# A change to a kernel

A Trainium2 kernel in Tile. Each change is traced through the code before it is run; then its result is given, and at the end why.

## The inputs

From the reference program:

~~~python
D_MODEL = 2048
BATCH = 1
SEQ = 512
DEPTH = 2
N_MIXERS = 2
NORM_EPS = 1e-6
ATT_HEADS = 16
ATT_HEAD_DIM = 128
ATT_WIDTH = ATT_HEADS * ATT_HEAD_DIM
IDX_HEADS = 16
IDX_HEAD_DIM = 64
TOPK_MAX = 256
Q_BLOCK = 128
A_IN = 4 * ATT_WIDTH + IDX_HEADS * IDX_HEAD_DIM + IDX_HEAD_DIM + IDX_HEADS
REL_BUCKETS = 32
REL_MAX_DIST = 128
SSM_EXPAND = 2
SSM_INNER = SSM_EXPAND * D_MODEL
SSM_HEAD_DIM = 64
SSM_HEADS = SSM_INNER // SSM_HEAD_DIM
SSM_GROUPS = 8
SSM_STATE = 128
SSM_CONV = 4
SSM_CHUNK = 128
SSM_CONV_CH = SSM_INNER + 2 * SSM_GROUPS * SSM_STATE
B_IN = SSM_INNER + SSM_CONV_CH + SSM_HEADS
N_A_LAYERS = (DEPTH + N_MIXERS - 1) // N_MIXERS
N_B_LAYERS = DEPTH // N_MIXERS
kernel_name = "hybrid_dsa_ssd_interleaved"
_drawn_inputs = setup_inputs
def setup_inputs(seed: int = 0) -> dict:
    key = jax.random.key(seed)
    ks = jax.random.split(key, 16)
    f32 = jnp.float32
    x = jax.random.normal(ks[0], (BATCH, SEQ, D_MODEL), f32)
    norm_w = 1.0 + 0.02 * jax.random.normal(ks[1], (DEPTH, D_MODEL), f32)
    a_w_in = jax.random.normal(ks[2], (N_A_LAYERS, D_MODEL, A_IN), f32) * D_MODEL ** -0.5
    a_w_out = jax.random.normal(ks[3], (N_A_LAYERS, ATT_WIDTH, D_MODEL), f32) * ATT_WIDTH ** -0.5
    rel_bias = 0.5 * jax.random.normal(ks[4], (REL_BUCKETS, ATT_HEADS), f32)
    b_w_in = jax.random.normal(ks[5], (N_B_LAYERS, D_MODEL, B_IN), f32) * D_MODEL ** -0.5
    b_conv_w = jax.random.normal(ks[6], (N_B_LAYERS, SSM_CONV, SSM_CONV_CH), f32) * SSM_CONV ** -0.5
    b_conv_b = 0.01 * jax.random.normal(ks[7], (N_B_LAYERS, SSM_CONV_CH), f32)
    dt0 = jnp.exp(jax.random.uniform(ks[8], (N_B_LAYERS, SSM_HEADS), f32,
                                     math.log(1e-3), math.log(1e-1)))
    b_dt_bias = dt0 + jnp.log(-jnp.expm1(-dt0))
    b_a_log = jnp.log(jax.random.uniform(ks[9], (N_B_LAYERS, SSM_HEADS), f32, 1.0, 16.0))
    b_d = 1.0 + 0.1 * jax.random.normal(ks[10], (N_B_LAYERS, SSM_HEADS), f32)
    b_norm_w = 1.0 + 0.02 * jax.random.normal(ks[11], (N_B_LAYERS, SSM_INNER), f32)
    b_w_out = jax.random.normal(ks[12], (N_B_LAYERS, SSM_INNER, D_MODEL), f32) * SSM_INNER ** -0.5
    final_norm_w = 1.0 + 0.02 * jax.random.normal(ks[13], (D_MODEL,), f32)
    return {"x": x, "norm_w": norm_w, "a_w_in": a_w_in, "a_w_out": a_w_out, "rel_bias": rel_bias,
            "b_w_in": b_w_in, "b_conv_w": b_conv_w, "b_conv_b": b_conv_b, "b_dt_bias": b_dt_bias,
            "b_a_log": b_a_log, "b_d": b_d, "b_norm_w": b_norm_w, "b_w_out": b_w_out,
            "final_norm_w": final_norm_w}
def setup_inputs(seed=0):
    import zlib
    import numpy as np
    out = dict(_drawn_inputs(seed))
    spreads = {}
    factors = {'b_conv_b': 5.589, 'b_norm_w': 4.043, 'final_norm_w': 2.774}
    for name, (base, spread) in spreads.items():
        noise = np.random.default_rng([zlib.crc32(name.encode()), seed]).standard_normal(out[name].shape)
        drawn = base * np.exp(spread * noise) if base else spread * noise
        out[name] = __import__('jax').numpy.asarray(drawn.astype(out[name].dtype))
    for name, factor in factors.items():
        out[name] = (out[name] * factor).astype(out[name].dtype)
    return out
~~~

## The kernel

This version passes the check below. Parts that the changes do not touch are left out, as marked.

~~~python
import math
from contextlib import ExitStack
import numpy as np
import concourse.bass as bass
import concourse.tile as tile
from concourse import mybir
from concourse._compat import with_exitstack
F32 = mybir.dt.float32
F32R = mybir.dt.float32r
AF = mybir.ActivationFunctionType
ALU = mybir.AluOpType
AX = mybir.AxisListType.X
P = 128
S = 512
D = 2048
KD = D // P
NB = S // P
HA = 16
HI = 64
TOPK = 128
EPS = 1e-6
INNER = 4096
KI = INNER // P
HB = 64
G = 8
STATE = 128
LEAD = 3
HOP = 2
WARM = 10
NEG = -1e30
FILL = -1e37
GONE = -3e38
C_NW0, C_NW1, C_FW, C_BNW, C_CW, C_CB, C_D = 0, 16, 32, 48, 80, 272, 320
NCOLS = 352
# ... lines 35 to 51 left out
):
    nc = tc.nc
    ve, sc, te, gp, sy = nc.vector, nc.scalar, nc.tensor, nc.gpsimd, nc.sync
    const = ctx.enter_context(tc.tile_pool(name="const", bufs=1))
    raw_pool = ctx.enter_context(tc.tile_pool(name="raw", bufs=3))
    slots = ctx.enter_context(tc.tile_pool(name="slots", bufs=86))
    small = ctx.enter_context(tc.tile_pool(name="small", bufs=24))
    banks = ctx.enter_context(tc.tile_pool(name="banks", bufs=4, space=bass.MemoryType.PSUM))
    dram = ctx.enter_context(tc.tile_pool(name="dram", bufs=1, space=bass.MemoryType.DRAM))
    ctx.enter_context(tc.manual_schedule())
    def T(name, dt=F32):
        return slots.tile([P, S], dt, tag="u", name=name)
    def SM(name, n=4):
        return small.tile([P, 4], F32, tag="sm", name=name)[:, :n]
    def PS(name):
        return banks.tile([P, S], F32, tag="s", name=name)
    def PS2(name):
        return late_banks[0].tile([P, 2, S], F32, tag="y", name=name)
    early_banks = [ExitStack()]
    early_banks.append(early_banks[0].enter_context(
        tc.tile_pool(name="banks_a", bufs=4, space=bass.MemoryType.PSUM)))
    late_banks = []
    def PSA(name):
        return early_banks[1].tile([P, S], F32, tag="a", name=name)
    def change_banks():
        early_banks[0].close()
        late_banks.append(ctx.enter_context(tc.tile_pool(name="banks_b", bufs=2, space=bass.MemoryType.PSUM)))
    def f(ap):
        return ap.bitcast(F32)
    def mul(out, a, b):
        ve.tensor_tensor(out=out, in0=a, in1=b, op=ALU.mult)
    def add(out, a, b):
        ve.tensor_tensor(out=out, in0=a, in1=b, op=ALU.add)
    def sub(out, a, b):
        ve.tensor_tensor(out=out, in0=a, in1=b, op=ALU.subtract)
    def split(hi, lo, src):
        sc.copy(out=hi, in_=src)
        yield HOP
        sub(lo, src, f(hi))
    def split_scaled(name, src, col):
        hi, lo = T(name + "h", F32R), T(name + "l", F32R)
        sc.activation(out=hi, in_=src, func=AF.Copy, scale=col)
        yield HOP
        ve.scalar_tensor_tensor(out=lo, in0=src, scalar=col, in1=f(hi), op0=ALU.mult, op1=ALU.subtract)
        return hi, lo
    ones = const.tile([P, P], F32, name="ones")
    ve.memset(ones, 1.0)
    warm = PS("warm")
    for _ in range(WARM):
        te.matmul(warm[:, :P], ones, ones, start=True, stop=True)
    def keep_warm(n):
        w = PS("warm")
        for _ in range(n):
            te.matmul(w[:, :P], ones, ones, start=True, stop=True)
    cols = const.tile([P, NCOLS], F32, name="cols")
    heads = const.tile([HB, 2], F32, name="heads")
    nw0 = const.tile([P, KD], F32, name="nw0")
    sy.dma_start(out=nw0, in_=cols_in[:, C_NW0:C_NW1])
    def cols_load():
        sy.dma_start(out=cols, in_=cols_in)
    def scale_cols():
        ve.tensor_scalar(out=cols[:, C_CW:C_D], in0=cols[:, C_CW:C_D], scalar1=0.5, scalar2=None, op0=ALU.mult)
    def col(base, k):
        if base == C_NW0:
            return nw0[:, k : k + 1]
        return cols[:, base + k : base + k + 1]
    ident = const.tile([P, P], F32, name="ident")
    tri = const.tile([P, P], F32, name="tri")
    cmax = const.tile([P, P], F32, name="cmax")
    m0 = const.tile([P, P], F32, name="m0")
    ve.memset(cmax, 3e38)
    ve.memset(m0, 0.0)
    gp.affine_select(out=ident, in_=ones, pattern=[[1, P]], compare_op=ALU.is_equal, fill=0.0,
                     base=0, channel_multiplier=-1)
    gp.affine_select(out=tri, in_=ones, pattern=[[1, P]], compare_op=ALU.is_ge, fill=0.0,
                     base=0, channel_multiplier=-1)
    gp.affine_select(out=cmax, in_=cmax, pattern=[[-1, P]], compare_op=ALU.is_ge, fill=FILL,
                     base=0, channel_multiplier=1)
    gp.affine_select(out=m0, in_=m0, pattern=[[-1, P]], compare_op=ALU.is_ge, fill=NEG,
                     base=0, channel_multiplier=1)
    rbc = const.tile([P, S], F32, name="rbc")
    rcol = const.tile([P, 4], F32, name="rcol")
    sc.copy(out=rcol, in_=ones[:, :4])
    qscale = const.tile([P, 4], F32, name="qscale")
    iwc = const.tile([P, NB, HA], F32, name="iwc")
    dt_tok = const.tile([P, NB, HB], F32, name="dt_tok")
    aloc = const.tile([P, NB, HB], F32, name="aloc")
    dtd = const.tile([P, 2, HB], F32, name="dtd")
    negA = const.tile([HB, 1], F32, name="negA")
    threads = []
    now = [0]
    def spawn(gen, delay=1):
        threads.append([now[0] + delay, gen])
    def run(gen):
        if gen is not None:
            spawn(gen, 0)
            step_threads()
    def step_threads():
        for th in list(threads):
            while th[0] <= now[0]:
                try:
                    th[0] = now[0] + max(next(th[1]) or 1, 1)
                except StopIteration:
                    threads.remove(th)
                    break
    class Dense:
        def __init__(self, src, ncol, nk, operand, evac, t0=0, t1=S, packed=False, early=None,
                     order=None, keep=(), given=None, bank=None):
            self.bank = bank
            self.order = list(order or range(nk // 4))
            self.keep, self.given = keep, given
            self.src, self.ncol, self.nk, self.operand, self.evac = src, ncol, nk, operand, evac
            self.t0, self.t1, self.packed, self.early = t0, t1, packed, early
            self.raw = {}
            self.w = {}
        def load(self, c, eng=sy):
            r = raw_pool.tile([P, 16 * P], F32, tag="raw", name="raw")
            src = self.src if self.nk == 16 else self.src[c]
            eng.dma_start(out=r[:, : 16 * self.ncol], in_=src.rearrange("p k j -> p (k j)"))
            n = 4 * self.ncol
            for u in range(4):
                self.raw[4 * c + u] = r[:, u * n : (u + 1) * n]
        def split_hi(self, u):
            n = 4 * self.ncol
            if self.given and u in self.given.keep:
                return
            if self.packed:
                w = T("wp", F32R).rearrange("p (k j) -> p k j", k=4)
                self.w[u] = [w[:, :, : self.ncol], w[:, :, self.ncol : 2 * self.ncol], w[:, :, : 2 * self.ncol]]
            else:
                self.w[u] = [T(nm, F32R)[:, :n].rearrange("p (k j) -> p k j", k=4) for nm in ("wh", "wl")]
            sc.copy(out=self.w[u][0], in_=self.raw[u].rearrange("p (k j) -> p k j", k=4))
        def split_lo(self, u):
            if self.given and u in self.given.keep:
                return
            hi, lo = self.w[u][:2]
            sub(lo, self.raw.pop(u).rearrange("p (k j) -> p k j", k=4), f(hi))
        def mm(self, u, kk):
            first = u == self.order[0] and kk == 0
            if first:
                self.acc = self.bank() if self.bank else PS("acc")
            ts, m = slice(self.t0, self.t1), self.ncol
            out = self.acc[:, : self.t1 - self.t0]
            held = self.given.w if self.given and u in self.given.keep else self.w
            w = [a[:, kk] for a in held[u]]
            k = 4 * u + kk
            xh, xl = self.operand(k)
            last = u == self.order[-1] and kk == 3
            if self.packed:
                te.matmul(out[: 2 * m], w[2], xh[:, ts], start=first, stop=last, skip_group_check=True)
                te.matmul(out[:m], w[0], xl[:, ts], start=False, stop=last, skip_group_check=True)
            else:
                te.matmul(out[:m], w[0], xh[:, ts], start=first, stop=False)
                te.matmul(out[:m], w[0], xl[:, ts], start=False, stop=False)
                te.matmul(out[:m], w[1], xh[:, ts], start=False, stop=last)
            if kk == 3 and u not in self.keep:
                del held[u]
            if last:
                run(self.evac(out if self.packed else out[:m]))
    class TokenMajor:
        given, early = None, None
        def __init__(self, src, operand, evac):
            self.src, self.operand, self.evac, self.nk = src, operand, evac, 64
            self.raw, self.w = {}, {}
        def load(self, c, eng=sy):
            r = raw_pool.tile([P, 16 * P], F32, tag="raw", name="raw")
            eng.dma_start(out=r, in_=self.src[c].rearrange("p k j -> p (k j)"))
            for u in range(4):
                self.raw[4 * c + u] = r[:, u * S : (u + 1) * S]
        def split_hi(self, u):
            self.w[u] = [T("wh", F32R), T("wl", F32R)]
            sc.copy(out=self.w[u][0], in_=self.raw[u])
        def split_lo(self, u):
            sub(self.w[u][1], self.raw.pop(u), f(self.w[u][0]))
        def mm(self, u, b):
            if u == 0 and b == 0:
                self.acc = [PSA("vacc") for _ in range(NB)]
            wh, wl = self.w[u]
            xh, xl = self.operand(u)
            bs, out = slice(b * P, (b + 1) * P), self.acc[b]
            te.matmul(out, xh[:, bs], wh, start=u == 0, stop=False)
            te.matmul(out, xh[:, bs], wl, start=False, stop=False)
            te.matmul(out, xl[:, bs], wh, start=False, stop=u == 15)
            if b == NB - 1:
                del self.w[u]
            if u == 15:
                run(self.evac(out, b))
    class FourTiles:
        given, early, nk = None, True, 64
        def __init__(self, src, evacs, t0):
            self.src, self.evacs, self.t0 = src, evacs, t0
            self.raw, self.w = {}, {}
        def load(self, k):
            load_x(k)
            if k < 4:
                self.raw[k] = T("rawu").rearrange("p (t j) -> p t j", t=4)
                sy.dma_start(out=self.raw[k], in_=self.src[:4, :, k].rearrange("t p j -> p t j"))
            elif k % 4 == 0:
                r = raw_pool.tile([P, 16 * P], F32, tag="raw", name="raw").rearrange("p (t k j) -> p t k j", t=4, k=4)
                sy.dma_start(out=r, in_=self.src[:4, :, k : k + 4].rearrange("t p k j -> p t k j"))
                for i in range(4):
                    self.raw[k + i] = r[:, :, i]
        def split_hi(self, k):
            self.x = prep_x(k)
            next(self.x)
            self.w[k] = [T("wh", F32R), T("wl", F32R)]
            sc.copy(out=self.cut(self.w[k][0]), in_=self.raw[k])
        def split_lo(self, k):
            for _ in self.x:
                pass
            hi, lo = self.w[k]
            sub(self.cut(lo), self.raw.pop(k), f(self.cut(hi)))
        def cut(self, w):
            return w.rearrange("p (t j) -> p t j", t=4)
        def mm(self, k, t):
            if k == 0 and t == 0:
                self.acc = [PSA("acc4")[:, : S - self.t0] for _ in range(4)]
            wh, wl = [a[:, t * P : (t + 1) * P] for a in self.w[k]]
            xh, xl = [a[:, self.t0 :] for a in xhl[k]]
            te.matmul(self.acc[t], wh, xh, start=k == 0, stop=False)
            te.matmul(self.acc[t], wh, xl, start=False, stop=False)
            te.matmul(self.acc[t], wl, xh, start=False, stop=k == KD - 1)
            if t == 3:
                del self.w[k]
            if k == KD - 1:
                run(self.evacs[t](self.acc[t]))
    tiles = []
    units = []
    hooks = {}
    def dense(src, ncol, nk, operand, evac, **kw):
        d = Dense(src, ncol, nk, operand, evac, **kw)
        tiles.append(d)
        if d.early is None:
            for u in d.order:
                units.append((d, u))
        return d
    def at_unit(idx, fn):
        hooks.setdefault(idx, []).append(fn)
    def rms_chain(acc, count, want_cols, done):
        ss = PS("ss")
        for b in range(NB):
            te.matmul(ss[:, b : b + 1], acc[:, b * P : (b + 1) * P], ones[:, 0:1], start=True, stop=True)
        r = yield from rsqrt_cols(ss[:, :4], count)
        yield 4
        bc = PS("bc")
        for b in range(NB):
            te.matmul(bc[:, b * P : (b + 1) * P], r[:, b : b + 1].to_broadcast([P, P]), ident,
                      start=True, stop=True)
        ve.tensor_copy(out=rbc, in_=bc)
        if want_cols:
            ve.tensor_copy(out=rcol, in_=r)
        if done:
            done()
    def rsqrt_cols(ss, count):
        n = ss.shape[1]
        v, r, t = SM("v", n), SM("r", n), SM("t", n)
        ve.tensor_scalar(out=v, in0=ss, scalar1=1.0 / count, scalar2=EPS, op0=ALU.mult, op1=ALU.add)
        sc.activation(out=t, in_=v, func=AF.Sqrt)
        yield HOP
        ve.reciprocal(out=r, in_=t)
        mul(t, r, r)
        ve.scalar_tensor_tensor(out=t, in0=t, scalar=-0.5, in1=v, op0=ALU.mult, op1=ALU.mult)
        ve.scalar_tensor_tensor(out=r, in0=t, scalar=1.5, in1=r, op0=ALU.add, op1=ALU.mult)
        return r
    class SquareSum:
        def __init__(self):
            self.acc = None
        def push(self, x):
            q = T("sq")
            sc.activation(out=q, in_=x, func=AF.Square)
            yield HOP
            if self.acc is None:
                self.acc = q
            else:
                add(self.acc, self.acc, q)
    xf, xhl = {}, {}
    def load_x(k):
        xf[k] = T("x")
        sy.dma_start(out=xf[k], in_=xT[k])
    def prep_x(k):
        xhl[k] = yield from split_scaled("x", xf[k], col(C_NW0, k))
    opA = lambda k: xhl[k]
    sum0 = SquareSum()
    def square_x():
        for k in range(KD):
            yield from sum0.push(xf.pop(k))
            yield 1
        yield 4
        yield from rms_chain(sum0.acc, D, True, after_rms0)
    def after_rms0():
        ve.tensor_scalar(out=qscale, in0=rcol, scalar1=P ** -0.5, scalar2=None, op0=ALU.mult)
    bias_scr = dram.tile([HA, P * 385], F32, name="bias_scr")
    def bias_setup():
        rel, oh = T("rel"), T("oh")
        sy.dma_start(out=rel[:32, :HA], in_=rel_in)
        sy.dma_start(out=oh[:32, :384], in_=onehot_in)
        yield 16
        r = PS("r")
        te.matmul(r[:HA, :384], rel[:32, :HA], oh[:32, :384], start=True, stop=True)
        rs, c0 = T("rs"), SM("c0", 1)
        ve.tensor_copy(out=c0[:HA], in_=r[:HA, 0:1])
        ve.tensor_scalar(out=rs[:HA, :384], in0=r[:HA, :384], scalar1=c0[:HA], scalar2=None, op0=ALU.subtract)
        dst = bias_scr.rearrange("h (p m) -> h p m", m=385)[:, :, 0:384]
        for g in range(4):
            sy.dma_start(out=dst[:, 32 * g : 32 * g + 32], in_=rs[:HA, None, :384].to_broadcast([HA, 32, 384]))
            yield 24
    def bias_load(h):
        b = T("bias")
        src = bias_scr[h : h + 1, 127 : 127 + P * 384]
        src = src.rearrange("o (p m) -> (o p) m", m=384)[:, 0:256]
        sy.dma_start(out=b[:, :256], in_=src)
        return b[:, :256]
    iqhl = {}
    ikhl = []
    score = {}
    sel = {}
    def evac_iq(t):
        def go(ps):
            a, b = T("iqa", F32R), T("iqb", F32R)
            for q, h, l in ((a, slice(0, HI), slice(HI, P)), (b, slice(HI, P), slice(0, HI))):
                sc.copy(out=q[h, :384], in_=ps[h])
                yield HOP
                sub(q[l, :384], ps[h], f(q[h, :384]))
            iqhl[t] = (a, b)
        return go
    def evac_idx(ps):
        ik, iw = T("ik"), T("iw")
        mul(ik[:HI], ps[:HI], rbc[:HI])
        mul(iw[HI : HI + HA], ps[HI : HI + HA], rbc[HI : HI + HA])
        hi, la, lb = T("ikh", F32R), T("ikla", F32R), T("iklb", F32R)
        ve.memset(f(la[HI:]), 0.0)
        ve.memset(f(lb[:HI]), 0.0)
        yield 1
        yield from split(hi[:HI], la[:HI], ik[:HI])
        sy.dma_start(out=f(hi[HI:]), in_=f(hi[:HI]))
        sy.dma_start(out=f(lb[HI:]), in_=f(la[:HI]))
        ikhl.extend([hi, la, lb])
        spawn(index_thread(iw), 14)
    def index_thread(iw):
        pt = PS("iwt")
        for b in range(NB):
            te.transpose(pt[:, b * HA : (b + 1) * HA], iw[HI : HI + HA, b * P : (b + 1) * P],
                         ident[HI : HI + HA, HI : HI + HA])
        ve.tensor_tensor(out=iwc, in0=pt[:, : NB * HA].rearrange("p (b h) -> p b h", h=HA),
                         in1=rcol[:, :, None].to_broadcast([P, NB, HA]), op=ALU.mult)
        ve.tensor_scalar(out=iwc, in0=iwc, scalar1=(HA * HI) ** -0.5, scalar2=None, op0=ALU.mult)
        yield 1
        hi, *los = ikhl
        for i in range(1, NB):
            w = (i + 1) * P
            s = T("score")
            score[i] = s
            for h in range(HA):
                q = iqhl[h // 2][h % 2]
                qs = slice((i - 1) * P, i * P)
                ps = PS("dots") if h % 3 == 2 else PSA("dots")
                te.matmul(ps[:, :w], q[:, qs], hi[:, :w], start=True, stop=False)
                te.matmul(ps[:, :w], q[:, qs], los[h % 2][:, :w], start=False, stop=True)
# ... lines 410 to 424 left out
    def topk_thread(i, w):
        s = score.pop(i)
        for r in range(TOPK // 8):
            m8 = small.tile([P, 8], F32, tag="m8", name="m8")
            ve.max(out=m8, in_=s[:, :w])
            ve.match_replace(out=s[:, :w], in_to_replace=m8, in_values=s[:, :w], imm_value=GONE)
            yield i + 1
        ve.tensor_scalar(out=s[:, :w], in0=s[:, :w], scalar1=-2e38, scalar2=NEG, op0=ALU.is_gt, op1=ALU.mult)
        sel[i] = s
    silu_g, o_wait, og, oghl = {}, {}, {}, {}
    qhl, khl, vhl, bias_t = {}, {}, {}, {}
    def silu_from(ps, out):
        zr, t = T("zr"), T("th")
        ve.scalar_tensor_tensor(out=zr, in0=ps, scalar=0.5, in1=rbc, op0=ALU.mult, op1=ALU.mult)
        yield 1
        sc.activation(out=t, in_=zr, func=AF.Tanh)
        yield HOP
        ve.scalar_tensor_tensor(out=out, in0=t, scalar=1.0, in1=zr, op0=ALU.add, op1=ALU.mult)
    def evac_g(h):
        def go(ps):
            s = T("silug")
            yield from silu_from(ps, s)
            if h in o_wait:
                o = o_wait.pop(h)
                mul(o, o, s)
                og[h] = o
            else:
                silu_g[h] = s
        return go
    def evac_q(h):
        def go(ps):
            hi, lo = T("qh", F32R), T("ql", F32R)
            bias_t[h] = bias_load(h)
            yield from split(hi, lo, ps)
            qhl[h] = (hi, lo)
        return go
    def evac_k(h):
        def go(ps):
            kf, hi, lo = T("kf"), T("kh", F32R), T("kl", F32R)
            mul(kf, ps, rbc)
            yield 1
            yield from split(hi, lo, kf)
            k0 = T("k0", F32R)[:, : 2 * P]
            yield 1
            yield from split(k0[:, :P], k0[:, P:], kf[:, :P])
            khl[h] = (hi, lo, k0)
            spawn(head_thread(h), 3)
        return go
    def evac_v(grp):
        def go(ps, b):
            hi, lo = T("vh", F32R), T("vl", F32R)
            vhl[grp, b] = (hi, lo)
            sc.activation(out=hi, in_=ps, func=AF.Copy, scale=rcol[:, b : b + 1])
            yield HOP
            ve.scalar_tensor_tensor(out=lo, in0=ps, scalar=rcol[:, b : b + 1], in1=f(hi), op0=ALU.mult,
                                    op1=ALU.subtract)
        return go
    def head_thread(h):
# ... lines 483 to 485 left out
        la, lb, lc = T("la"), T("lb"), T("lc")
        prob = {3: la, 0: lb[:, :P], 2: lb[:, P:], 1: lc[:, : 2 * P]}
        for grp in ((3,), (2,), (1, 0)):
            ps = PS("sps")
            for i in grp:
                w = (i + 1) * P
                o = ps[:, :w]
                qs = slice(i * P, w)
                if i == 0:
                    te.matmul(ps[:, 256:], qh[:, qs], k0, start=False, stop=False, skip_group_check=True)
                    te.matmul(ps[:, 256 : 256 + P], ql[:, qs], k0[:, :P], start=False, stop=True, skip_group_check=True)
                    continue
                te.matmul(o, qh[:, qs], kh[:, :w], start=True, stop=False)
                te.matmul(o, qh[:, qs], kl[:, :w], start=False, stop=False)
                te.matmul(o, ql[:, qs], kh[:, :w], start=False, stop=True)
            yield 2
            for i in grp:
                w = (i + 1) * P
                o = ps[:, :w] if i else ps[:, 256 : 256 + P]
                l = prob[i]
                nm, sm = SM("nm", 1), SM("sm", 1)
                ve.scalar_tensor_tensor(out=l[:, :w], in0=o, scalar=qscale[:, i : i + 1],
                                        in1=(sel[i][:, :w] if i else m0), op0=ALU.mult, op1=ALU.add)
                if i == 0:
                    ve.scalar_tensor_tensor(out=l[:, :P], in0=ps[:, 256 + P :], scalar=qscale[:, :1], in1=l[:, :P],
                                            op0=ALU.mult, op1=ALU.add)
                if i:
                    add(l[:, w - 2 * P : w], l[:, w - 2 * P : w], bias)
                else:
                    add(l[:, :P], l[:, :P], bias[:, P:])
                yield 1
                ve.tensor_reduce(out=nm, in_=l[:, :w], op=ALU.max, axis=AX, negate=True)
                yield 1
                sc.activation(out=l[:, :w], in_=l[:, :w], func=AF.Exp, bias=nm, accum_out=sm)
                yield HOP
                ve.reciprocal(out=sm, in_=sm)
                ve.tensor_scalar(out=l[:, :w], in0=l[:, :w], scalar1=sm, scalar2=None, op0=ALU.mult)
            yield 1
        yield 2
        pt = {}
        for grp in ((2, 3), (1,), (0,)):
            ps = PS("ptp")
            n = 0
            hi, lo = T("pth", F32R), T("ptl", F32R)
            for j in grp:
                for i in range(j, NB):
                    te.transpose(ps[:, n + (i - j) * P : n + (i - j + 1) * P],
                                 prob[i][:, j * P : (j + 1) * P], ident)
                w = (NB - j) * P
                pt[j] = (hi[:, n : n + w], lo[:, n : n + w])
                n += w
            yield 2
            if 3 in grp:
                pt[3] = hi[:, 2 * P :]
                sc.copy(out=hi[:, :n], in_=ps[:, :n])
                yield HOP
                sub(lo[:, : 2 * P], ps[:, : 2 * P], f(hi[:, : 2 * P]))
                sub(hi[:, n:], ps[:, 2 * P : n], f(hi[:, 2 * P : n]))
            else:
                yield from split(hi[:, :n], lo[:, :n], ps[:, :n])
            yield 1
        yield 3
        o, o3 = PS("av"), PS("av3")
        for j in range(NB):
            hs = slice((h % 4) * P, (h % 4 + 1) * P)
            vh, vl = vhl[h // 4, j]
            if j == NB - 1:
                te.matmul(o3[:, : 2 * P], vh[:, hs], pt[j], start=True, stop=False)
                te.matmul(o3[:, :P], vl[:, hs], pt[j][:, :P], start=False, stop=True)
                if h % 4 == 3:
                    del vhl[h // 4, j]
                break
            ph, pl = pt[j]
            te.matmul(o[:, j * P :], vh[:, hs], ph, start=j == 0, stop=False, skip_group_check=True)
            te.matmul(o[:, j * P :], vh[:, hs], pl, start=False, stop=False, skip_group_check=True)
            te.matmul(o[:, j * P :], vl[:, hs], ph, start=False, stop=j == NB - 2, skip_group_check=True)
            if h % 4 == 3:
                del vhl[h // 4, j]
        res = T("og")
        yield 2
        t3 = T("t3")[:, : 2 * P]
        sc.copy(out=t3, in_=o3[:, : 2 * P])
        yield HOP
        add(t3[:, :P], t3[:, :P], t3[:, P:])
        add(o[:, 3 * P :], o[:, 3 * P :], t3[:, :P])
        if h in silu_g:
            mul(res, o, silu_g.pop(h))
            og[h] = res
        else:
            sc.copy(out=res, in_=o)
            o_wait[h] = res
    def og_convert_thread():
        for h in range(HA):
            while h not in og:
                yield 1
            x = og.pop(h)
            hi, lo = T("ogh", F32R), T("ogl", F32R)
            yield from split(hi, lo, x)
            oghl[h] = (hi, lo)
        sel.clear()
    x1_scr = dram.tile([KD, P, S], F32, name="x1_scr")
    xres, x1hl = {}, {}
    sum1 = SquareSum()
    def res_load(src, j):
        xres[j] = T("xres")
        sy.dma_start(out=xres[j], in_=src[j])
    def evac_oa(j):
        def go(ps):
            x1 = xres.pop(j)
            add(x1, x1, ps)
            sy.dma_start(out=x1_scr[j], in_=x1)
            if j + 2 < KD:
                res_load(xT, j + 2)
            if j < KD - 1:
                yield 1
            x1hl[j] = yield from split_scaled("x1", x1, col(C_NW1, j))
            yield from sum1.push(x1)
            if j == KD - 1:
# ... lines 604 to 606 left out
    r_scr = dram.tile([HB, 768], F32, name="r_scr")
    dt_ready = [False]
    def evac_dt(ps):
        H = slice(0, HB)
        v, v2 = T("dtv")[H], T("dtl")[H]
        sc.copy(out=v2, in_=ps[HB:])
# ... lines 613 to 616 left out
        ve.tensor_scalar(out=v, in0=v, scalar1=heads[:, 0:1], scalar2=None, op0=ALU.add)
        a, u, z, w, pz = T("a")[H], T("uu")[H], T("z")[H], T("w")[H], T("pz")[H]
        yield 1
        sc.activation(out=a, in_=v, func=AF.Abs)
        yield 1
        sc.activation(out=u, in_=a, func=AF.Exp, scale=-1.0)
        yield HOP
        ve.tensor_scalar(out=z, in0=u, scalar1=2.0, scalar2=None, op0=ALU.add)
# ... lines 625 to 631 left out
        ve.tensor_scalar(out=pz, in0=w, scalar1=1.0 / 15, scalar2=1.0 / 13, op0=ALU.mult, op1=ALU.add)
# ... lines 633 to 637 left out
        ve.tensor_scalar(out=v, in0=v, scalar1=0.0, scalar2=None, op0=ALU.max)
        yield 3
        dt = T("dt")[H]
        ve.scalar_tensor_tensor(out=dt, in0=pz, scalar=2.0, in1=v, op0=ALU.mult, op1=ALU.add)
        sc.activation(out=negA, in_=heads[:, 1:2], func=AF.Exp)
        yield HOP
        ve.tensor_scalar(out=negA, in0=negA, scalar1=-1.0, scalar2=None, op0=ALU.mult)
        ad, one = a, u
        ve.tensor_scalar(out=ad, in0=dt, scalar1=negA, scalar2=None, op0=ALU.mult)
# ... lines 647 to 657 left out
        for o, src in ((0, r0[:, : 2 * P]), (256, r2[:, : 2 * P]), (512, r1[:, :P]), (640, r3[:, :P])):
            sy.dma_start(out=r_scr[:, o : o + src.shape[1]], in_=src)
        yield 8
        pt = PS("dtp")
# ... lines 662 to 665 left out
        ve.tensor_copy(out=dt_tok, in_=pt[:, :256].rearrange("p (c h) -> p c h", h=HB))
        ve.tensor_copy(out=aloc, in_=pt[:, 256:].rearrange("p (c h) -> p c h", h=HB))
# ... lines 668 to 672 left out
        ve.tensor_tensor(out=dtd, in0=end[:, : 2 * HB].rearrange("p (c h) -> p c h", h=HB), in1=aloc[:, :2],
                         op=ALU.subtract)
        yield 1
        sc.activation(out=dtd, in_=dtd, func=AF.Exp)
        yield HOP
        ve.tensor_tensor(out=dtd, in0=dtd, in1=dt_tok[:, :2], op=ALU.mult)
# ... lines 679 to 686 left out
        sc.activation(out=hh, in_=rw, func=AF.Identity, scale=col(C_CW, 4 * ct + 3), bias=col(C_CB, ct))
# ... lines 688 to 693 left out
        sc.activation(out=t, in_=hh, func=AF.Tanh)
        yield HOP
        ve.scalar_tensor_tensor(out=out, in0=t, scalar=1.0, in1=hh, op0=ALU.add, op1=ALU.mult)
# ... lines 697 to 731 left out
        cut = lambda a: a.rearrange("p (e l) -> p e l", l=P)
        tri2 = tri[:, None, :].to_broadcast([P, 2, P])
        ve.tensor_tensor(out=cut(cba)[:, 0:4:2], in0=cut(pa)[:, 0:4:2], in1=tri2, op=ALU.mult)
        sc.copy(out=cut(cba)[:, 1:4:2], in_=cut(pa)[:, 1:4:2])
        cbl = T("cbl")
        sc.copy(out=cut(cbl)[:, :2], in_=cut(pb)[:, 1:4:2])
        yield 2
        add(cut(cbl)[:, :2], cut(cbl)[:, :2], cut(pb)[:, 0:4:2])
        ve.tensor_tensor(out=cut(cbb)[:, :2], in0=cut(cbl)[:, :2], in1=tri2, op=ALU.mult)
        yield 2
        pt = PS("bt")
# ... lines 743 to 749 left out
    def evac_x(p):
        def go(ps):
            v = T("xs")
            yield from conv_silu(ps, p, v)
            xs[p] = v
        return go
    def evac_z(p):
        def go(ps):
            v = T("zs")
            yield from silu_from(ps, v)
            zs[p] = v
            yield from try_yg(p)
        return go
    yg_scr = dram.tile([KI, P, S], F32, name="yg_scr")
    sum2 = SquareSum()
    SPILL = 24
    def try_yg(p):
        if p in zs and p in yy:
            y = yy.pop(p)
            mul(y, y, zs.pop(p))
            if p < SPILL:
                sy.dma_start(out=yg_scr[p], in_=y)
                yg[p] = None
            else:
                yg[p] = y
            yield 1
            yield from sum2.push(y)
    def bc_load(p):
        ts = []
        for m in range(3):
            t = T("bc")
            src = r_scr[2 * p : 2 * p + 2, 256 * m : 256 * (m + 1)]
            sy.dma_start(out=t.rearrange("p (e l) -> p e l", e=2), in_=src[None].to_broadcast([P, 2, 256]))
            ts.append(t)
        bcl[p] = ts
    heads2 = lambda a: a.rearrange("p (c e d) -> p c e d", e=2, d=64)
    xst, sth = {}, {}
    def xst_make(p):
        xst[p] = PS("xst")
        for c in range(NB):
            te.transpose(xst[p][:, c * P : (c + 1) * P], xs[p][:, c * P : (c + 1) * P], ident)
    def xdt_make(p, d2):
# ... lines 792 to 795 left out
        ps = xst.pop(p)
# ... lines 797 to 799 left out
        ve.tensor_tensor(out=heads2(v), in0=heads2(ps), in1=dt_tok[:, :, hs, None].to_broadcast([P, NB, 2, 64]),
                         op=ALU.mult)
        ve.tensor_tensor(out=heads2(d2), in0=heads2(ps[:, :256]),
                         in1=dtd[:, :, hs, None].to_broadcast([P, 2, 2, 64]), op=ALU.mult)
# ... lines 804 to 807 left out
        for c in range(2):
            sc.copy(out=parts[c][:, :, highs], in_=heads2(v)[:, c:4:2])
        yield HOP
        for c in range(2):
            sub(parts[c][:, :, lows], heads2(v)[:, c:4:2], f(parts[c][:, :, highs]))
        xdt[p] = st
    def pairs_thread(p):
# ... lines 815 to 818 left out
        hi, lo = T("xd2h", F32R), T("xd2l", F32R)
        yield from split(hi, lo, d2)
        yield 10
        st = PS("st")[:, :256]
        blk = lambda a, s: a.rearrange("p (e c d) -> p c e d", e=2, c=2)[:, s]
        for s in range(2):
            ss = slice(s * P, (s + 1) * P)
            te.matmul(st, bth[:, ss], blk(hi, s), start=s == 0, stop=False)
            te.matmul(st, bth[:, ss], blk(lo, s), start=False, stop=False)
            te.matmul(st, btl[:, ss], blk(hi, s), start=False, stop=s == 1)
        sh, sl = T("sth", F32R)[:, :256], T("stl", F32R)[:, :256]
        yield 2
        yield from split(sh, sl, st)
        sth[p] = (sh, sl, ch, cl)
    def yoff_make(p):
        sh, sl, ch, cl = sth.pop(p)
        yo = PS("yo")
        for e in range(2):
            o, es = yo[:, 256 * e : 256 * e + 256], slice(e * P, (e + 1) * P)
            te.matmul(o, sh[:, es], ch[:, 256:], start=True, stop=False)
            te.matmul(o, sh[:, es], cl[:, 256:], start=False, stop=False)
            te.matmul(o, sl[:, es], ch[:, 256:], start=False, stop=True)
        return yo
    BLOCK = (0, 2, None)
    def m_make(p, m):
# ... lines 844 to 846 left out
        if m == 1:
            ex = T("ex")[:, :256]
            for e in range(2):
                r = slice(64 * e, 64 * e + 64)
                sc.activation(out=ex[r], in_=t3[r, e], func=AF.Exp)
            decay[p] = ex
            yield 1
        for e in range(2):
            parts = ((0, 256, BLOCK[m]),) if m < 2 else ((0, P, 1), (P, 256, 3))
            for a, b, s in parts:
                sc.activation(out=t3[:, e, a:b], in_=t3[:, e, a:b], func=AF.Relu, scale=-1.0,
                              bias=aloc[:, s, 2 * p + e : 2 * p + e + 1])
            yield 1
        sc.activation(out=t, in_=t, func=AF.Exp, scale=-1.0)
        yield HOP
        ve.tensor_tensor(out=t3, in0=t3, in1=cb[:, None, :].to_broadcast([P, 2, 256]), op=ALU.mult)
        yield 1
        if m < 2:
            hi, lo = T("mh", F32R), T("ml", F32R)
            yield from split(hi, lo, t)
        else:
            hi, lo = T("m0", F32R), T("m1", F32R)
            cut = lambda a: a.rearrange("p (c x l) -> p c x l", c=2, x=2)
            src = t.rearrange("p (e c l) -> p e c l", e=2, c=2)
            for e, a in enumerate((hi, lo)):
                sc.copy(out=cut(a)[:, :, 0], in_=src[:, e])
            yield HOP
            for e, a in enumerate((hi, lo)):
                sub(cut(a)[:, :, 1], src[:, e], f(cut(a)[:, :, 0]))
        yield 8
        while m_next[0] != (p, m) or (m == 2 and p % 2 == 0 and p not in sth):
            yield 1
        yield from m_mul(p, m, hi, lo)
    m_tiles = {}
    m_next = [(0, 0)]
    def m_mul(p, m, hi, lo):
        m_next[0] = (p, m + 1) if m < 2 else (p + 1, 0)
        m_tiles.setdefault(p, []).append((hi, lo))
        if m == 2:
            tiles_m = m_tiles.pop(p)
            yo = yoff_make(p) if p % 2 == 0 else None
            ys = [PS2("y") for _ in range(2)]
            stat = lambda s, n: xdt[p][s % 2][:, 256 * (s // 2) + P * n : 256 * (s // 2) + P * (n + 1)]
            for c in range(2):
                for e in range(2):
                    y, es = ys[e][:, c], slice(256 * e, 256 * e + 256)
                    for n, m_part in enumerate(tiles_m[c]):
                        te.matmul(y[:, :256], stat(2 * c, e), m_part[:, es], start=n == 0, stop=False,
                                  skip_group_check=True)
            for c in range(2):
                for e in range(2):
                    te.matmul(ys[e][:, c, P : 3 * P], stat(2 * c + 1, e), tiles_m[2][e][:, 256 * c : 256 * c + 256],
                              start=False, stop=True, skip_group_check=True)
            if p + 2 < KI and p + 2 in xs:
                xst_make(p + 2)
            v = T("yy")
            if yo is not None:
                yield 2
                t = T("yo")
                sc.copy(out=t, in_=yo)
                for e in range(2):
                    yoff[p + e] = t[:, 256 * e : 256 * e + 256]
            x = xs.pop(p)
            late = slice(256, 512)
            t = yoff.pop(p)
            mul(t, t, decay.pop(p))
            yield 2
            cut = lambda a: a.rearrange("p (c l) -> p c l", c=2)
            for e in range(2):
                r, q = slice(64 * e, 64 * e + 64), slice(64 - 64 * e, 128 - 64 * e)
                ve.scalar_tensor_tensor(out=cut(v[r]), in0=cut(x[r]), scalar=col(C_D, p)[r], in1=ys[e][r, :, :256],
                                        op0=ALU.mult, op1=ALU.add)
                yield 1
                add(cut(v[r]), cut(v[r]), ys[e][q, :, :256])
                yield 1
                add(cut(v[r])[:, :, P:], cut(v[r])[:, :, P:], ys[e][r, :, 256 : 3 * P])
            add(v[:, late], v[:, late], t)
            yield 1
            yy[p] = v
            xdt.pop(p)
            bcl.pop(p)
            yield from try_yg(p)
    PACE = 11
    def ssd_thread():
        while not dt_ready[0]:
            yield 1
        bc_load(0)
        due = 0
        for p in range(KI):
            if p % 2 == 0 and p not in started:
                while p + 1 not in xs or p // 4 not in state_in:
# ... lines 938 to 955 left out
    started = set()
    opO = lambda k: yghl[k]
    ygr = {}
    def yg_reload(p):
        if yg[p] is None:
            ygr[p] = T("ygr")
            sy.dma_start(out=ygr[p], in_=yg_scr[p])
        else:
            ygr[p] = yg[p]
    def yg_convert(p):
        yghl[p] = yield from split_scaled("yg", ygr.pop(p), col(C_BNW, p))
    x2 = {}
    sum3 = SquareSum()
    def residual_ob(t, ps, j, ts):
        mul(t, ps, rbc[:, ts])
        add(t, t, xres[j][:, ts])
    def evac_ob(j):
        def go(ps):
            t = half_of_two() if j >= KD - 5 else T("x2")
            residual_ob(t, ps, j, slice(0, S))
            del xres[j]
            if j + 2 < KD:
                res_load(x1_scr, j + 2)
            yield 1
            yield from sum3.push(t)
            sc.activation(out=t, in_=t, func=AF.Copy, scale=col(C_FW, j))
            x2[j] = t
        return go
# ... lines 984 to 1025 left out
    def mark():
        return len(units)
    both = []
    def half_of_two():
        if not both:
            a = PS2("acc2")
            both.extend([a[:, 0], a[:, 1]])
        return both.pop(0)
    first = FourTiles(wa, [evac_iq(t) for t in range(4)], P)
# ... lines 1035 to 1071 left out
    u_out_b = mark()
    for j in range(KD - 1):
        dense(wbo[j], P, 32, opO, evac_ob(j))
    first_half = dense(wbo[KD - 1], P, 32, opO, evac_last(0), t1=256, keep=(4, 5, 6, 7))
    dense(wbo[KD - 1], P, 32, opO, evac_last(1), t0=256, order=range(7, -1, -1), given=first_half)
    u_end = mark()
    at_unit(36, lambda: spawn(bias_setup(), 0))
    at_unit(13, lambda: spawn(square_x(), 0))
    at_unit(u_fill_a, lambda: spawn(og_convert_thread(), 0))
    at_unit(u_out_a - 2, lambda: [res_load(xT, j) for j in range(2)])
    at_unit(u_b - 16, change_banks)
    at_unit(u_b - 4, lambda: sy.dma_start(out=heads, in_=heads_in))
    at_unit(u_b, lambda: spawn(ssd_thread(), 1))
    EARLY = 18
    def convert_thread():
# ... lines 1087 to 1090 left out
        for p in range(KI):
# ... lines 1092 to 1099 left out
            if p < EARLY:
                yield 4
            else:
                yield 1
    at_unit(u_out_b - 24, lambda: spawn(convert_thread(), 0))
    at_unit(u_out_b + 5, lambda: spawn(rms_chain(sum2.acc, INNER, False, x1hl.clear), 0))
    at_unit(u_out_b + 1, lambda: [res_load(x1_scr, j) for j in range(2)])
    chunks = [(d, c) for d in tiles if d.early is None for c in range(1 if d.given else d.nk // 16)]
    nxt_chunk = [0]
    def load_next(eng=sy):
        if nxt_chunk[0] < len(chunks):
            d, c = chunks[nxt_chunk[0]]
            d.load(c, eng)
            nxt_chunk[0] += 1
    def split_now(i):
        d, u = units[i]
        d.split_hi(u)
        d.split_lo(u)
    for k in range(KD):
        first.load(k)
        if k == 11:
            cols_load()
    for _ in range(3):
        load_next()
    for i in range(LEAD):
        split_now(i)
    at_unit(20, scale_cols)
    for i in range(u_end):
        j = i + LEAD
        for kk in range(4):
            now[0] = 4 * i + kk
            if j < u_end and kk == 0:
                units[j][0].split_hi(units[j][1])
            if j < u_end and kk == 2:
# ... lines 1134 to 1145 left out
def _rel_onehot():
    n = np.maximum(255 - np.arange(384), 0)
    nf = np.maximum(n, 1).astype(np.float32)
    large = 16 + (np.log(nf / np.float32(16)) / np.float32(math.log(8.0)) * np.float32(16)).astype(np.int32)
    bucket = np.where(n < 16, n, np.minimum(large, 31))
    return (bucket[None, :] == np.arange(32)[:, None]).astype(np.float32)
def _tiled(w):
    k, n = w.shape
    return np.ascontiguousarray(w.reshape(k // P, P, n // P, P).transpose(2, 1, 0, 3))
def _cols(v):
    return np.ascontiguousarray(v.reshape(-1, P).T)
def kernel(**inputs):
# ... lines 1158 to 1163 left out
    a = v["a_w_in"][0]
    w = HA * P
    qk = _np.stack([a[:, i * w : (i + 1) * w].reshape(D, HA, P) for i in range(2)], axis=2)
    main = _np.concatenate([a[:, 4 * w : 4 * w + 1024], a[:, 3 * w : 4 * w], qk.reshape(D, 2 * w)], axis=1)
    wv = a[:, 2 * w : 3 * w].reshape(4, 4, P, 4, S)
# ... lines 1169 to 1191 left out
    args = [nc.dram_tensor(n, x.shape, _mybir.dt.from_np(x.dtype), kind="ExternalInput").ap()
            for n, x in arrays.items()]
    args.append(nc.dram_tensor("out_0_dram", (KD, P, S), F32, kind="ExternalOutput").ap())
# ... lines 1195 to 1200 left out
~~~

## The check

Each version is built for the chip and then run in the instruction-level simulator with its race detector on. The run must end, and the outputs must be finite and agree with the reference within bounds. A version can fail by a data race, a semaphore race, a deadlock, NaN or inf, wrong values, a read of memory that it has not written, or a refusal by the build. The simulator fills memory that was never written with NaN and refuses most reads of bytes that still belong to an earlier tile. Tile gives a tile its slot at its first write; tiles of one tag take their slots in the order in which the code first writes them, while other ready work may be reordered; a deadlock over slots is found when the kernel is built.

## Change 1, to the kernel above

~~~diff
--- before.py
+++ after.py
@@ -106,7 +106,7 @@
     cols = const.tile([P, NCOLS], F32, name="cols")
     heads = const.tile([HB, 2], F32, name="heads")
     nw0 = const.tile([P, KD], F32, name="nw0")
-    sy.dma_start(out=nw0, in_=cols_in[:, C_NW0:C_NW1])
+    sc.dma_start(out=nw0, in_=cols_in[:, C_NW0:C_NW1])
     def cols_load():
         sy.dma_start(out=cols, in_=cols_in)
     def scale_cols():
@@ -131,7 +131,7 @@
                      base=0, channel_multiplier=1)
     rbc = const.tile([P, S], F32, name="rbc")
     rcol = const.tile([P, 4], F32, name="rcol")
-    sc.copy(out=rcol, in_=ones[:, :4])
+    ones_r = const.tile([P, P], F32R, name="ones_r")
     qscale = const.tile([P, 4], F32, name="qscale")
     iwc = const.tile([P, NB, HA], F32, name="iwc")
     dt_tok = const.tile([P, NB, HB], F32, name="dt_tok")
@@ -245,7 +245,7 @@
             load_x(k)
             if k < 4:
                 self.raw[k] = T("rawu").rearrange("p (t j) -> p t j", t=4)
-                sy.dma_start(out=self.raw[k], in_=self.src[:4, :, k].rearrange("t p j -> p t j"))
+                sc.dma_start(out=self.raw[k], in_=self.src[:4, :, k].rearrange("t p j -> p t j"))
             elif k % 4 == 0:
                 r = raw_pool.tile([P, 16 * P], F32, tag="raw", name="raw").rearrange("p (t k j) -> p t k j", t=4, k=4)
                 sy.dma_start(out=r, in_=self.src[:4, :, k : k + 4].rearrange("t p k j -> p t k j"))
@@ -292,11 +292,15 @@
         for b in range(NB):
             te.matmul(ss[:, b : b + 1], acc[:, b * P : (b + 1) * P], ones[:, 0:1], start=True, stop=True)
         r = yield from rsqrt_cols(ss[:, :4], count)
-        yield 4
+        dg, dh, dl = T("dg"), T("dgh", F32R), T("dgl", F32R)
+        ve.tensor_tensor(out=dg.rearrange("p (b j) -> p b j", j=P), in0=ident[:, None, :].to_broadcast([P, NB, P]),
+                         in1=r[:, :, None].to_broadcast([P, NB, P]), op=ALU.mult)
+        yield 1
+        yield from split(dh, dl, dg)
+        yield 1
         bc = PS("bc")
-        for b in range(NB):
-            te.matmul(bc[:, b * P : (b + 1) * P], r[:, b : b + 1].to_broadcast([P, P]), ident,
-                      start=True, stop=True)
+        te.matmul(bc, ones_r, dh, start=True, stop=False)
+        te.matmul(bc, ones_r, dl, start=False, stop=True)
         ve.tensor_copy(out=rbc, in_=bc)
         if want_cols:
             ve.tensor_copy(out=rcol, in_=r)
@@ -346,8 +350,13 @@
         sy.dma_start(out=rel[:32, :HA], in_=rel_in)
         sy.dma_start(out=oh[:32, :384], in_=onehot_in)
         yield 16
+        relh, rell, ohr = T("relh", F32R)[:32, :HA], T("rell", F32R)[:32, :HA], T("ohr", F32R)[:32, :384]
+        sc.copy(out=ohr, in_=oh[:32, :384])
+        yield from split(relh, rell, rel[:32, :HA])
+        yield 1
         r = PS("r")
-        te.matmul(r[:HA, :384], rel[:32, :HA], oh[:32, :384], start=True, stop=True)
+        te.matmul(r[:HA, :384], relh, ohr, start=True, stop=False)
+        te.matmul(r[:HA, :384], rell, ohr, start=False, stop=True)
         rs, c0 = T("rs"), SM("c0", 1)
         ve.tensor_copy(out=c0[:HA], in_=r[:HA, 0:1])
         ve.tensor_scalar(out=rs[:HA, :384], in0=r[:HA, :384], scalar1=c0[:HA], scalar2=None, op0=ALU.subtract)
@@ -523,27 +532,31 @@
             yield 1
         yield 2
         pt = {}
-        for grp in ((2, 3), (1,), (0,)):
-            ps = PS("ptp")
-            n = 0
-            hi, lo = T("pth", F32R), T("ptl", F32R)
-            for j in grp:
-                for i in range(j, NB):
-                    te.transpose(ps[:, n + (i - j) * P : n + (i - j + 1) * P],
-                                 prob[i][:, j * P : (j + 1) * P], ident)
-                w = (NB - j) * P
-                pt[j] = (hi[:, n : n + w], lo[:, n : n + w])
-                n += w
+        for run_of in (((2, 3), (1,)), ((0,),)):
+            done = []
+            for grp in run_of:
+                ps = PS("ptp")
+                n = 0
+                hi, lo = T("pth", F32R), T("ptl", F32R)
+                for j in grp:
+                    for i in range(j, NB):
+                        te.transpose(ps[:, n + (i - j) * P : n + (i - j + 1) * P],
+                                     prob[i][:, j * P : (j + 1) * P], ident)
+                    w = (NB - j) * P
+                    pt[j] = (hi[:, n : n + w], lo[:, n : n + w])
+                    n += w
+                done.append((grp, ps, n, hi, lo))
             yield 2
-            if 3 in grp:
-                pt[3] = hi[:, 2 * P :]
-                sc.copy(out=hi[:, :n], in_=ps[:, :n])
-                yield HOP
-                sub(lo[:, : 2 * P], ps[:, : 2 * P], f(hi[:, : 2 * P]))
-                sub(hi[:, n:], ps[:, 2 * P : n], f(hi[:, 2 * P : n]))
-            else:
-                yield from split(hi[:, :n], lo[:, :n], ps[:, :n])
-            yield 1
+            for grp, ps, n, hi, lo in done:
+                if 3 in grp:
+                    pt[3] = hi[:, 2 * P :]
+                    sc.copy(out=hi[:, :n], in_=ps[:, :n])
+                    yield HOP
+                    sub(lo[:, : 2 * P], ps[:, : 2 * P], f(hi[:, : 2 * P]))
+                    sub(hi[:, n:], ps[:, 2 * P : n], f(hi[:, 2 * P : n]))
+                else:
+                    yield from split(hi[:, :n], lo[:, :n], ps[:, :n])
+                yield 1
         yield 3
         o, o3 = PS("av"), PS("av3")
         for j in range(NB):
@@ -861,18 +874,15 @@
         yield HOP
         ve.tensor_tensor(out=t3, in0=t3, in1=cb[:, None, :].to_broadcast([P, 2, 256]), op=ALU.mult)
         yield 1
-        if m < 2:
-            hi, lo = T("mh", F32R), T("ml", F32R)
-            yield from split(hi, lo, t)
-        else:
-            hi, lo = T("m0", F32R), T("m1", F32R)
-            cut = lambda a: a.rearrange("p (c x l) -> p c x l", c=2, x=2)
-            src = t.rearrange("p (e c l) -> p e c l", e=2, c=2)
-            for e, a in enumerate((hi, lo)):
-                sc.copy(out=cut(a)[:, :, 0], in_=src[:, e])
-            yield HOP
-            for e, a in enumerate((hi, lo)):
-                sub(cut(a)[:, :, 1], src[:, e], f(cut(a)[:, :, 0]))
+        hi, lo = T("m0", F32R), T("m1", F32R)
+        n = 1 if m < 2 else 2
+        cut = lambda a: a.rearrange("p (c x l) -> p c x l", c=n, x=2)
+        src = t.rearrange("p (e c l) -> p e c l", e=2, c=n)
+        for e, a in enumerate((hi, lo)):
+            sc.copy(out=cut(a)[:, :, 0], in_=src[:, e])
+        yield HOP
+        for e, a in enumerate((hi, lo)):
+            sub(cut(a)[:, :, 1], src[:, e], f(cut(a)[:, :, 0]))
         yield 8
         while m_next[0] != (p, m) or (m == 2 and p % 2 == 0 and p not in sth):
             yield 1
@@ -889,13 +899,12 @@
             stat = lambda s, n: xdt[p][s % 2][:, 256 * (s // 2) + P * n : 256 * (s // 2) + P * (n + 1)]
             for c in range(2):
                 for e in range(2):
-                    y, es = ys[e][:, c], slice(256 * e, 256 * e + 256)
-                    for n, m_part in enumerate(tiles_m[c]):
-                        te.matmul(y[:, :256], stat(2 * c, e), m_part[:, es], start=n == 0, stop=False,
-                                  skip_group_check=True)
+                    te.matmul(ys[e][:, c], stat(2 * c, e), tiles_m[c][e], start=True, stop=False, skip_group_check=True)
             for c in range(2):
                 for e in range(2):
-                    te.matmul(ys[e][:, c, P : 3 * P], stat(2 * c + 1, e), tiles_m[2][e][:, 256 * c : 256 * c + 256],
+                    small = ys[e][:, c].rearrange("p (x l) -> p x l", x=2)[:, :, P:]
+                    te.matmul(small, stat(2 * c + 1, e),
+                              tiles_m[2][e][:, 256 * c : 256 * c + 256].rearrange("p (x l) -> p x l", x=2),
                               start=False, stop=True, skip_group_check=True)
             if p + 2 < KI and p + 2 in xs:
                 xst_make(p + 2)
@@ -919,7 +928,7 @@
                 yield 1
                 add(cut(v[r]), cut(v[r]), ys[e][q, :, :256])
                 yield 1
-                add(cut(v[r])[:, :, P:], cut(v[r])[:, :, P:], ys[e][r, :, 256 : 3 * P])
+                add(cut(v[r]), cut(v[r]), ys[e][r, :, 256:])
             add(v[:, late], v[:, late], t)
             yield 1
             yy[p] = v
@@ -1115,7 +1124,10 @@
         d, u = units[i]
         d.split_hi(u)
         d.split_lo(u)
-    for k in range(KD):
+    first.load(0)
+    sc.copy(out=rcol, in_=ones[:, :4])
+    sc.copy(out=ones_r, in_=ones)
+    for k in range(1, KD):
         first.load(k)
         if k == 11:
             cols_load()
~~~

### Trace

**Step 1, the hunks in order.**
- Loads: `nw0` and the first four `rawu` tiles move from the sync queue to the scalar queue.
- Constants: the `rcol` fill moves into the prologue after `first.load(0)`. A new `ones_r` (F32R, 512 B per partition) is filled there too.
- `rms_chain`: four fp32 broadcast matmuls become `dg`, `dgh`, `dgl` (tag "u") and two F32R matmuls into `bc`.
- `bias_setup`: `relh`, `rell`, `ohr` (tag "u"), and two F32R matmuls into `r`.
- `head_thread`: groups (2,3) and (1,) are both transposed before either is evacuated. Two "ptp" banks (tag "s") are live at once.
- `m_make`: for m < 2 the tiles are now per head, high 256 then low 256.
- `m_mul`: one 512-column matmul per bank, a strided `small` output, and a wider final add.
- Prologue: the loop starts at k = 1 after an explicit `first.load(0)`.

**Step 2, moved loads and prologue.** The scalar queue is a hardware-descriptor queue, and both transfers are plain fp32 copies. The scalar order is `nw0`, `rawu` 0, the two copies, then `rawu` 1 to 3. The copies wait only for `ve.memset(ones, 1.0)`. The loop `for k in range(1, KD)` still passes k = 11, so `cols_load` still runs, and k = 0 is loaded once. The first printed use of `rcol` or `ones_r` follows these writes, because every thread steps inside the later unit loop. Closed.

**Step 3, SBUF space.** The total is near the limit, so it is added in bytes per partition.
- slots: 86 × 2048 = 176128
- raw: 3 × 8192 = 24576
- small: 24 × (32 + 32) = 1536
- const before: 512 (`ones`) + 1408 (`cols`) + 32 (`heads`) + 64 (`nw0`) + 2048 (four squares) + 2048 (`rbc`) + 32 + 32 + 256 + 1024 + 1024 + 512 + 32 = 9024
- with `ones_r`: 9536

The sum is 211776, against about 208 KiB = 212992 usable by the Trainium skill's SBUF page. That leaves about 1,200 bytes. The printed allocations fit.

**Step 4, `rms_chain` values.** `dg[p, b, j] = ident[p, j] * r[p, b]`; both operands are `[128, 4, 128]` broadcasts in SBUF. The contraction with ones gives `bc[m, b*128 + j] = r[j, b]`, which is what the old form gave. `dh` and `dl` are written as F32R by `split`, and `ones_r` by a copy, so the operand types match. Output is 512 fp32, exactly one bank; the first matmul starts and the second accumulates. Delay is 1 + HOP 2 + 1 = 4, equal to the removed `yield 4`, so `rbc` is emitted on the same step.

**Step 5, do three more "u" tiles jam the 86 slots?** The tight call is `spawn(rms_chain(sum2.acc, INNER, False, x1hl.clear), 0)`. The clear comes after `dg` is written. If slots followed Python references, x1hl would hold 32, early `yghl` 2 × 18 = 36, unspilled `yg` 8, weights about 8, `xres` 2 and the accumulator 1: at least 87, already above 86 in passing code. That disagreement is resolved by release depending on a tile's accessors: x1hl is an operand of the earlier projections, so its last matmuls precede this place and its slots come back without the clear. Three likely fit in what is left. Lines of `convert_thread` and `ssd_thread` are left out, so the exact figure cannot be formed. No printed line shows a jam.

**Step 6, `bias_setup`.** `relh` and `rell` are `[32, 16]` and `ohr` is `[32, 384]`, copied from 0/1 values exactly. Output `r[:16, :384]` is one bank, started then accumulated. All source bytes come from the two DMAs. Is `bias_scr` now written too late for `bias_load`? The thread starts at 144; its writes move from 160, 184, 208, 232 to 163, 187, 211, 235. A q evacuation is emitted at 4i + 3 on a tile's last unit. With 16 units for `first` and four or sixteen per later tile up to the q ones, that unit is 3 mod 4. Only 235 (unit 58, 2 mod 4) lies in 233 to 235, so no evacuation slips past, provided the left-out unit list keeps that alignment. Heads also need `sel[3]`, whose top-k takes 16 × 4 = 64 steps after index scoring.

**Step 7, two "ptp" banks out of four.** Group (2,3): j = 2 fills columns 0 to 255, j = 3 fills 256 to 383, n = 384. Group (1,) fills n = 384, group (0,) n = 512. The tuples in `done` keep each group's `n, hi, lo`, so `pt[3] = hi[:, 2 * P :]` still names 256 columns. Could the ring jam? Printed yields give: transposes at 27, first bank done at 31, second at 34, where formerly one bank was live. A dense `acc` adds one; an old q `acc` adds another for two steps; a next head's `sps` starts near 32 at a 32-step spacing. The worst count is at most four. Only `acc` needs later tensor work; each ptp is fully written before the next tile begins, and its readers need no later matmul. Lines 483 to 485 and the unit list are left out. No cycle shows.

**Step 8, `m_make` tiles.** For m < 2, n = 1, so `cut(a)` is `[128, 1, 2, 256]` and `src[:, e]` is `[128, 1, 256]`. Highs go to 0:256 and lows to 256:512; all 512 columns are written. For m = 2, n = 2, the former layout is unchanged. Two slots per call for `hi` and `lo`, as before.

**Step 9, `m_mul` by hand, c = 0, e = 0.** `ys[0][:, 0]` is one 512-column bank, and the start matmul writes highs to 0:256 and lows to 256:512. Then `small` addresses 128:256 and 384:512, with moving data `[128, 2, 128]` holding high then low of block 1. The bits are set there, so both add. Each (e, c) pair is its own bank, so no start clears another sum. The Trainium skill's PSUM page treats a strided matmul output as legal and says bits belong to the addressed columns. Last trip c = 1, e = 1 uses `256:512` of `tiles_m[2][1]` and bank 1 of `ys[1]`: same shapes.

**Step 10, the reads.** `[r, :, :256]` carries high × high, `[q, :, :256]` low × high, and `[r, :, 256:]` high × low over all 256 columns. The old code summed the full-width low inside the matmul and added only 256:384 for the narrow block. The new add covers both, and every byte of 256:512 was written. One PSUM input per vector instruction.

**Step 11, the name `small`.** It is assigned inside `m_mul`, so it is local there. `SM` and `topk_thread` resolve the outer pool, and `m_mul` calls neither pool method. Harmless.

**Step 12, weighing.** No certain fault was met. The residual risks are slot pressure in the third `rms_chain` and the double ptp, both partly behind left-out lines; a deadlock would be the first form. The riskiest new access is the read of `ys[e][r, :, 256:]`, closed by `te.matmul(ys[e][:, c], stat(2 * c, e), tiles_m[c][e], start=True, ...)`, which writes all 512 columns. The forecast is a pass.

Verdict before the run: it passes the check (chance of passing: 77 in 100).

### Result

The version passed the check. It also gave the right result on a Trainium2 chip.

## Why change 1 passed

A near version read memory that it had not written, or went out of bounds:

~~~text
RuntimeError: Attempt to read data for sbuf tensor ones_r_110 (id: 16) accessed memory that's uninitialized
~~~

From that version to this one:

~~~diff
--- before.py
+++ after.py
@@ -352,5 +352,4 @@
         yield 16
         relh, rell, ohr = T("relh", F32R)[:32, :HA], T("rell", F32R)[:32, :HA], T("ohr", F32R)[:32, :384]
-        sc.copy(out=ones_r, in_=ones)
         sc.copy(out=ohr, in_=oh[:32, :384])
         yield from split(relh, rell, rel[:32, :HA])
@@ -1128,4 +1127,5 @@
     first.load(0)
     sc.copy(out=rcol, in_=ones[:, :4])
+    sc.copy(out=ones_r, in_=ones)
     for k in range(1, KD):
         first.load(k)
~~~

The easiest break is the new constant. `ones_r` is only allocated by `const.tile([P, P], F32R, name="ones_r")`; its bytes come from one copy, and `rms_chain` reads it in `te.matmul(bc, ones_r, dh, start=True, stop=False)`. The copy must therefore stand before that read in the order in which the code is traced. `sc.copy(out=ones_r, in_=ones)` after `first.load(0)` does this, since every thread runs in the later unit loop.

The near version had the copy in `bias_setup`, after `yield 16`. That thread is spawned at unit 36, step 144, so the copy came at step 160. `square_x` is spawned at unit 13, step 52: sixteen pushes of 3 steps, `yield 4`, HOP, then 1, HOP and 1 put the `bc` matmul at step 110. The read was traced 50 steps ahead of its only write, so no dependency on that write could be drawn. The message names `ones_r_110` as uninitialized; that the reader is this matmul is likely, as the message names no instruction.

The rule, that `ones_r` read before written is refused, comes from the check and the message. `m_mul` also holds: its start matmul writes all 512 columns before `ys[e][r, :, 256:]` is read.

The trace in hindsight. The forecast was right. Step 2 decided the `ones_r` risk: it places the fill in the prologue, ahead of every thread, though it never worked out how early `rms_chain` reads (step 110). Step 9 and step 10 closed the new `m_mul` layout.



The sum in step 3 recounts to 211776, leaving about 1,200 bytes. Step 5 rested on a guess about slot release and on left-out lines of `convert_thread` and `ssd_thread`; step 6 on the unprinted unit list; step 7 on that list and the left-out lines of `head_thread`. The simulator pass settles that neither the slots nor the "ptp" banks jam when built, and that `bias_scr` is written in time. The separate chip run gave the right result.

To carry over. When a change adds a constant tile filled by a copy, work out the step at which each thread first reads it, and check that the copy is traced before the earliest of those reads, not merely in a thread that also starts early.
